# A change to a kernel

A Trainium2 kernel in Tile for eight cores. Each change is traced through the code before it is run; then its result is given, and at the end why.

## The inputs

From the reference program:

~~~python
D_MODEL = 1024
BATCH = 1
SEQ = 256
DEPTH = 2
GRID_W = 64
CTX_LEN = 256
HEAD_DIM = 64
A_Q_HEADS = 16
A_KV_HEADS = 4
A_GROUP = A_Q_HEADS // A_KV_HEADS
WINDOW = 128
BLOCK = 128
B_HEADS = D_MODEL // (2 * HEAD_DIM)
N_EXPERTS = 16
N_GROUPS = 4
GROUP_SIZE = N_EXPERTS // N_GROUPS
TOP_K = 2
GROUP_SCORE_K = 2
D_EXPERT = D_MODEL // 2
ROPE_THETA = 10000.0
N_A_LAYERS = (DEPTH + 1) // 2
N_B_LAYERS = DEPTH // 2
DEEPNORM_ALPHA = (2 * DEPTH) ** 0.25
DEEPNORM_BETA = (8 * DEPTH) ** -0.25
LN_EPS = 1e-6
SUBLN_EPS = 1e-5
NEG_INF = -1e30
ATTN_SCALE = HEAD_DIM ** -0.5
kernel_name = "hybrid_swa_diffattn_sharedrouter_moe_dit"
F32 = jnp.float32
_drawn_inputs = setup_float32
def setup_float32(seed: int = 0) -> dict:
    key = jax.random.key(0)
    ks = jax.random.split(key, 22)
    def nrm(k, shape, scale):
        return jax.random.normal(k, shape, F32) * scale
    D = D_MODEL
    qa = A_Q_HEADS * HEAD_DIM
    kva = A_KV_HEADS * HEAD_DIM
    dq = B_HEADS * 2 * HEAD_DIM
    return {
        "x": nrm(ks[0], (BATCH, SEQ, D), 1.0),
        "c": nrm(ks[1], (BATCH, D), 1.0),
        "ctx": nrm(ks[2], (BATCH, CTX_LEN, D), 1.0),
        "c_ctx": nrm(ks[3], (D,), 1.0),
        "w_ada": nrm(ks[4], (DEPTH, D, 6 * D), 0.5 * D ** -0.5),
        "b_ada": nrm(ks[5], (DEPTH, 6 * D), 0.02),
        "wqkv_a": nrm(ks[6], (N_A_LAYERS, D, qa + 2 * kva), D ** -0.5),
        "wo_a": nrm(ks[7], (N_A_LAYERS, qa, D), qa ** -0.5 * DEEPNORM_BETA),
        "sink_a": nrm(ks[8], (N_A_LAYERS, A_Q_HEADS), 0.5),
        "wqkv_b": nrm(ks[9], (N_B_LAYERS, D, 3 * dq), D ** -0.5),
        "wo_b": nrm(ks[10], (N_B_LAYERS, dq, D), dq ** -0.5 * DEEPNORM_BETA),
        "lambda_b": nrm(ks[11], (N_B_LAYERS, 4, HEAD_DIM), 0.1),
        "subln_b": 1.0 + nrm(ks[12], (N_B_LAYERS, 2 * HEAD_DIM), 0.02),
        "ln_attn_g": 1.0 + nrm(ks[13], (DEPTH, D), 0.02),
        "ln_attn_b": nrm(ks[14], (DEPTH, D), 0.02),
        "ln_ffn_g": 1.0 + nrm(ks[15], (DEPTH, D), 0.02),
        "ln_ffn_b": nrm(ks[16], (DEPTH, D), 0.02),
        "w_router": nrm(ks[17], (D, N_EXPERTS), D ** -0.5),
        "router_bias": nrm(ks[18], (N_EXPERTS,), 0.01),
        "w_gate": nrm(ks[19], (DEPTH, N_EXPERTS, D, D_EXPERT), D ** -0.5),
        "w_up": nrm(ks[20], (DEPTH, N_EXPERTS, D, D_EXPERT), D ** -0.5),
        "w_down": nrm(ks[21], (DEPTH, N_EXPERTS, D_EXPERT, D), D_EXPERT ** -0.5 * DEEPNORM_BETA),
    }
def setup_float32(seed=0):
    import zlib
    import numpy as np
    out = dict(_drawn_inputs(seed))
    spreads = {}
    factors = {'b_ada': 3.048,
     'sink_a': 43.319,
     'lambda_b': 5.329,
     'subln_b': 113.424,
     'router_bias': 2.817}
    for name, (base, spread) in spreads.items():
        noise = np.random.default_rng([zlib.crc32(name.encode()), seed]).standard_normal(out[name].shape)
        drawn = base * np.exp(spread * noise) if base else spread * noise
        out[name] = __import__('jax').numpy.asarray(drawn.astype(out[name].dtype))
    for name, factor in factors.items():
        out[name] = (out[name] * factor).astype(out[name].dtype)
    return out
def setup_inputs():
    return {k: jnp.asarray(v).astype(jnp.bfloat16) for k, v in setup_float32(0).items()}
~~~

## The kernel

This version passes the check below. Parts that the changes do not touch are left out, as marked.

~~~python
import math
import numpy as np
import ml_dtypes
import concourse.bass as bass
from concourse import mybir
BF = mybir.dt.bfloat16
F32 = mybir.dt.float32
ALU = mybir.AluOpType
ACTF = mybir.ActivationFunctionType
AX = mybir.AxisListType
GROUPS = [list(range(8))]
ALL = ("core_a", "core_b", "hbm")
ALPHA = 4.0 ** 0.25
LN_EPS = 1e-6
SUBLN_EPS = 1e-5
LAM_INIT = 0.8 - 0.6 * math.exp(-0.3)
SCALE = 0.125
NOSYNC = mybir.DependencyInfo(mybir.DependencyClass.NoSync, mybir.DependencyReason.DATA)
SYNC = mybir.DependencyInfo(mybir.DependencyClass.Sync, mybir.DependencyReason.DATA)
def input_shard_spec():
    return {
        "c": (None, ALL),
        "c_ctx": (ALL,),
        "w_ada": (None, ALL, None),
        "w_gate": (None, ALL, None, None),
        "w_up": (None, ALL, None, None),
        "w_down": (None, ALL, None, None),
    }
def _tables():
    bf = ml_dtypes.bfloat16
    d = np.arange(128) % 64
    i = d % 32
    f = i % 16
    inv = 10000.0 ** (-(f.astype(np.float64)) / 16)
    tok = np.arange(256)
    pos = np.where((d // 32 == 0)[:, None], (tok // 64)[None], (tok % 64)[None])
    ang = pos * inv[:, None]
    sgn = np.where(i < 16, -1.0, 1.0)[:, None]
    q = np.arange(128)
    ident = np.eye(128)
    swap = np.zeros((128, 128))
    swap[q ^ 16, q] = 1
    upper = (q[:, None] < q[None, :]).astype(float)
    m0 = np.where(q[None, :] <= q[:, None], 0.0, -1e30)
    m1 = np.where(q[None, :] >= q[:, None], 0.0, -1e30)
    iota1 = np.broadcast_to(np.arange(1, 257)[None], (128, 256))
    cols = [ident, swap, np.cos(ang), sgn * np.sin(ang), upper, np.ones((128, 128)),
            np.full((128, 128), 1 / 1024), m0, m1, iota1]
    sel = np.zeros((128, 4, 128))
    for t in range(4):
        sel[t, t] = 1
    return np.concatenate(cols, axis=1).astype(bf), -sel.reshape(128, 512).astype(bf)
def kernel(tc, ins, outs):
    nc = tc.nc
    P = 128
    out = outs[0]
    eng = {"n": 0}
    with tc.sbuf_pool(name="sb", bufs=1) as sb, tc.sbuf_pool(name="wk", bufs=2) as wk, \
            tc.psum_pool(name="pp", bufs=8) as pp:
        def ps(shape, dtype=F32):
            return pp.tile(shape, dtype, name="ps", tag="ps")
        def T(name, shape, dtype=BF, tag=None):
            return sb.tile(shape, dtype, name=name, tag=tag or name)
        def W(name, shape, dtype=BF):
            return wk.tile(shape, dtype, name=name, tag=name)
        def evac(o, i):
            eng["n"] += 1
            if eng["n"] % 2:
                nc.scalar.copy(o, i)
            else:
                nc.vector.tensor_copy(o, i)
        def bcast(o, i, stream, **pat):
            with tc.collective(replica_groups=GROUPS, shared_outs=[o], sems=1, stream=stream) as cc:
                (recv,) = cc.sems
                cc.remote_dma_broadcast_einops(o, i, remote_sem=recv, **pat)
                cc.wait_inc(recv, 16, acquire=[o])
        window = [None]
        def load(dst, src):
            d = nc.sync.dma_start(dst, src)
            if window[0] is not None:
                tc.add_manual_dep(d.ins, window[0].ins.name, SYNC, reason="load window")
            return d
        def over(ap, axis, shape):
            return ap.unsqueeze(axis).to_broadcast(shape)
        pid = nc.partition_id()
        def after(late, early, info=NOSYNC):
            tc.add_manual_dep(late.ins, early.ins.name, info, reason="order")
        zz = T("zz", [P, 512])
        nc.vector.memset(zz[:], 0.0)
        zt1 = T("zt1", [P, 1], F32)
        cT, cst = T("cT", [P, 2]), T("cst", [P, 13 * 128])
        tables = _tables()
        table, table2 = nc.inline_tensor(tables[0], name="tables"), nc.inline_tensor(tables[1], name="tables2")
        tb = nc.scalar.preload_act_table_set("natural_log_exp_and_others")
        nc.sync.dma_start(cT[:, 0:1], ins["c"][0].rearrange("(p o) -> p o", o=1))
        ld = nc.scalar.dma_start(cT[:, 1:2], ins["c_ctx"][:].rearrange("(p o) -> p o", o=1))
        after(ld, tb)
        nc.scalar.activation(zt1[:], zz[:, 0:1], ACTF.Exp)
        def warm(n, cols=512):
            w = ps([P, 512])
            for _ in range(n):
                nc.tensor.matmul(w[:, 0:cols], zz[:, 0:128], zz[:, 0:cols], start=True, stop=True)
        warm(9)
        wadas = [T("wada%d" % l, [P, 6144]) for l in range(2)]
        load(wadas[0][:, 0:2048], ins["w_ada"][0, :, 0:2048])
        ld = nc.scalar.dma_start(cst[:, 0:768], table[:, 0:768])
        sink = T("sink", [P, 2])
        k = lambda n, m=1: cst[:, n * 128:(n + m) * 128]
        ident, swap, cosT, sinT, upper, ones, onesD = k(0), k(1), k(2, 2), k(4, 2), k(6), k(7), k(8)
        masks = [k(9), k(10)]
        iota1 = k(11, 2)
        selt = T("selt", [P, 4, 128])
        bada = T("bada", [96, P])
# ... lines 114 to 127 left out
        wg = [[T("wg%d%d" % (l, e), [P, 8, 512], tag="wg%d" % e) for e in range(2)] for l in range(2)]
        wu = [[T("wu%d%d" % (l, e), [P, 8, 512], tag="wo0%d" % e if l else None) for e in range(2)] for l in range(2)]
        wd = [[T("wd%d%d" % (l, e), [P, 4, 1024], tag="wada%d" % e if l else None) for e in range(2)] for l in range(2)]
        wb = T("wb", [P, 8, 3, 128])
        wqkv_b = ins["wqkv_b"][0].rearrange("(c p) f -> p c f", p=P)
        def load_wo(l, src):
            for n in range(2):
                load(wo[l][n][:], src[n * 512:(n + 1) * 512, :].rearrange("(c p) f -> p c f", p=P))
        def load_ex(dst, src):
            load(dst[:], src.rearrange("(c p) f -> p c f", p=P))
# ... lines 138 to 166 left out
        def mods_send(name, l, s0, s1, send=True):
            n = s1 - s0
            pm = ps([P, n, 2])
            for s in range(n):
                mm = nc.tensor.matmul(pm[:, s, :], wadas[l][:, (s0 + s) * 128:(s0 + s + 1) * 128], sc[:], start=True, stop=True)
                if s == n // 2:
                    cp = mm
            if not send:
                return lambda: mods_bcast(name, n, pm)
            return mods_bcast(name, n, pm), cp
        def mods_bcast(name, n, pm):
            part = T(name + "p", [P, n * 2])
            parts[name] = nc.scalar.copy(part[:], pm[:].rearrange("p s a -> p (s a)"))
            every = T(name + "e", [P, 8, n * 2], tag={"m0": "nr2", "m1": "nr1", "m2": "m2e"}[name])
            bcast(every[:], part[:], name, repeat="R p f -> S p R f")
            return every
        def mods_sum(every, l, s0, s1):
            n = s1 - s0
            red = ps([P, n, 2])
            for r in range(8):
                mm = nc.tensor.matmul(red[:].rearrange("p s a -> p (s a)"), ident, every[:, r, :], start=r == 0, stop=r == 7)
            nc.vector.tensor_tensor(modT[:, l, s0:s1, :], red[:], over(badaT[:, l, s0:s1], 2, [P, n, 2]), op=ALU.add)
            return mm
        e0, window[0] = mods_send("m0", 0, 0, 16)
        warm(3)
# ... lines 192 to 194 left out
        def x_banks(a):
            banks = {}
            for g in xgroups[a]:
                b = ps([P, len(g), 2, 128], BF)
                for n, c in enumerate(g):
                    banks[c] = b[:, n]
            return banks
        xps = [x_banks(0), None]
        pe = [None]
        def line(f, *a, **kw):
            i = f(*a, **kw)
            if pe[0] is not None:
                after(i, pe[0])
            pe[0] = i
            return i
        def x_transposes(bs, cs=corder):
            for c in cs:
                for b in bs:
                    mm = line(nc.tensor.transpose, xps[b // 2][c][:, b % 2, :], xr[:, b, c * 128:(c + 1) * 128], ident)
        x_transposes((0, 1), corder[:4])
        pb = ps([P, 128], BF)
        line(nc.tensor.transpose, pb[:, 0:96], bada[:], ident[0:96, 0:96])
        nc.vector.tensor_copy(badaT[:].rearrange("p l s -> p (l s)"), pb[:, 0:96])
# ... lines 218 to 227 left out
        def modulate(a):
            for c in corder:
# ... lines 230 to 233 left out
                if w:
                    mi = nc.scalar.activation(dst, src, ACTF.Identity, scale=s_, bias=b_)
                else:
                    mi = nc.vector.tensor_scalar(dst, src, s_, b_, op0=ALU.mult, op1=ALU.add)
                if mlast[w] is not None:
                    after(mi, mlast[w])
                mlast[w] = mi
        axl = T("axl", [P, 8, 2, 32])
        HS = [slice(0, 64), slice(64, 128)]
        def rope(dsts, src, tag, mid=None):
# ... lines 244 to 246 left out
            t = nc.vector.tensor_tensor(t2[:], src, cosT, op=ALU.mult)
            after(t, mlast[0])
            if mid:
                after(mid(), t)
            t = nc.vector.tensor_tensor(t1[:], p[:], sinT, op=ALU.mult)
            after(t, mlast[0])
            for h, d in dsts:
                mlast[0] = nc.vector.tensor_tensor(d, t1[h], t2[h], op=ALU.add)
            return mlast[0]
        def max_rows(name, mcol):
            p = ps([4, P], BF)
            nc.tensor.transpose(p[:], mcol, ident)
            m = mrows[name]
            nc.vector.tensor_copy(m[0:4], p[:])
            return m
        qA, qB = T("qA", [P, 2, 512]), T("qB", [P, 2, 256])
        nc.gpsimd.memset(qA[:], 0.0)
# ... lines 264 to 268 left out
        def qk(n, t0):
            d = ps([P, 256])
            for c in corder:
                line(nc.tensor.matmul, d[:], (wq, wkk)[n][:, c, :], hT[:, c, t0:t0 + 256], start=c == corder[0], stop=c == corder[-1])
            return d
        kT, raw = T("kT", [P, 512]), T("raw", [P, 2, 256])
        def row_max(name, tiles):
            mx, mb = T(name + "x", [P, 4], F32), T(name + "b", [P, 2, 2])
            for t, n, s in tiles:
                after(nc.vector.tensor_reduce(mx[:, t:t + n], s, axis=AX.X, op=ALU.max), mlast[0])
            mlast[0] = nc.vector.tensor_tensor(mb[:], mx[:].rearrange("p (h q) -> p h q", h=2), over(sink8[:], 2, [P, 2, 2]), op=ALU.max)
            return mb
        esi = []
        def sink_rows(name, mb):
            p = ps([4, P], BF)
            line(nc.tensor.transpose, p[:], mb[:].rearrange("p h q -> p (h q)"), ident)
            m = mrows[name]
            if name == "mlm":
                nc.scalar.copy(m[0:4], p[:])
            else:
                nc.vector.tensor_copy(m[0:4], p[:])
            ed, es = T(name + "d", [P, 2, 2], F32), T(name + "e", [P, 4], F32)
            nc.gpsimd.tensor_tensor(ed[:], over(sink8[:], 2, [P, 2, 2]), mb[:], op=ALU.subtract)
            esi.append(nc.scalar.activation(es[:], ed[:].rearrange("p h q -> p (h q)"), ACTF.Exp, scale=SCALE))
            return m, es
        oT = T("oT", [P, 8, 2, 32])
        def scores_t(a, kbs):
            sts = []
            for kb in kbs:
                st = ps([P, 2, 2, 128])
                line(nc.tensor.matmul, st[:].rearrange("p h q t -> p h (q t)"), kT[:, kb * 128:(kb + 1) * 128],
                                 qA[:, :, a * 256:a * 256 + 256], start=True, stop=False)
                for h in range(2):
                    if a == 0 and kb < 2:
                        line(nc.tensor.matmul, st[:, h, 1 - kb, :], masks[1 - kb], ident, start=False, stop=False)
                sts.append((kb, st))
            return sts
        def probs(sts, m, a):
            pTb = T("pT%d" % a, [P, len(sts), 4, 128], tag="yo" if a else "xg")
            ptiles = []
            for kb, st in sts:
                for t in range(4):
                    line(nc.tensor.matmul, st[:, t // 2, t % 2, :], selt[:, t, :], m[:], start=False, stop=t == 3)
                pT = pTb[:, len(ptiles)]
                after(nc.scalar.activation(pT.rearrange("p t q -> p (t q)"), st[:].rearrange("p h q t -> p (h q t)"), ACTF.Exp, scale=SCALE), esi[-1])
                ptiles.append((kb, pT))
            return ptiles
        def weigh(name, ptiles, es):
            o = ps([P, 4, 65])
            for t in range(4):
                for n, (kb, pT) in enumerate(ptiles):
                    line(nc.tensor.matmul, o[:, t, :], pT[:, t, :], vA[:, kb, :], start=n == 0, stop=n == len(ptiles) - 1)
            den, on = T(name + "dn", [P, 4], F32), T(name + "on", [P, 2, 2, 64])
            nc.vector.tensor_tensor(den[:], o[:, :, 64], es[:], op=ALU.add)
            nc.vector.reciprocal(den[:], den[:])
            nc.vector.tensor_tensor(on[:].rearrange("p q h d -> p h q d"), o[:, :, 0:64].rearrange("p (h q) d -> p h q d", h=2),
                                    over(den[:].rearrange("p (h q) -> p h q", h=2), 3, [P, 2, 2, 64]), op=ALU.mult)
            return on
        def emit(on, a):
            tp = ps([P, 2, 128], BF)
            for qb in range(2):
                nc.tensor.transpose(tp[:, qb, :], on[:, qb].rearrange("p h d -> p (h d)"), ident)
            if a:
                nc.scalar.copy(oT[:, :, a, :], tp[:].rearrange("p q (s t) -> p (q s) t", t=32))
            else:
                nc.vector.tensor_copy(oT[:, :, a, :], tp[:].rearrange("p q (s t) -> p (q s) t", t=32))
# ... lines 335 to 346 left out
        def project_v(bs):
            for b in bs:
                for c in range(8):
                    line(nc.tensor.matmul, vps[:, b, :], hT[:, c, b * 128:(b + 1) * 128], wv[:, c, :], start=c == 0, stop=c == 7)
# ... lines 351 to 358 left out
        tiles, ctiles = [], []
        for h in range(2):
            for qb in range(2):
# ... lines 362 to 364 left out
                line(nc.tensor.matmul, s[:, cut * 128:(cut + 1) * 128], ident, masks[qb], start=False, stop=True)
                tiles.append((2 * h + qb, 1, s[:]))
        mbl = row_max("ml", tiles)
        qc = qk(0, 256)
        for h in range(2):
            nc.scalar.copy(qA[HS[h], h, 256:512], qc[HS[h], :])
        stl = scores_t(0, (2, 3))
        for h in range(2):
            s = ps([P, 2, 256])
            for qb in range(2):
                line(nc.tensor.matmul, s[:, qb, :], qA[:, h, 256 + qb * 128:384 + qb * 128], kT[:, 256:512], start=True, stop=True)
            ctiles.append((2 * h, 2, s[:]))
        mbc = row_max("mc", ctiles)
        ml, el = sink_rows("mlm", mbl)
# ... lines 379 to 395 left out
        load(wu[0][0][:, 0:4], wu00[:, 0:4])
        xop = ps([P, 8, 64], BF)
        for c in range(8):
            nc.tensor.transpose(xop[:, c, :], xo[:, c * 128:(c + 1) * 128], ident[0:64, 0:64])
        nc.scalar.activation(axl[:].rearrange("p c a t -> p c (a t)"), xop[:], ACTF.Copy, scale=ALPHA)
        pb2 = ps([P, 128], BF)
        nc.tensor.transpose(pb2[:, 0:65], prm[0:65, :], ident[0:65, 0:65])
        nc.vector.tensor_copy(prmT[:].rearrange("p a l c -> p (a l c)"), pb2[:, 0:64])
        nc.vector.tensor_scalar(gsub[:], pb2[:, 64:65], 1.0 - LAM_INIT, None, op0=ALU.mult)
        warm(5)
        def affine(name, which, l, ml, s):
            g, b = prmT[:, which, l, :], prmT[:, which + 1, l, :]
            A, B = T(name + "A", [P, 8, 2], F32), T(name + "B", [P, 8, 2], F32)
            nc.vector.tensor_tensor(A[:], scp[:, ml, s], over(g, 2, [P, 8, 2]), op=ALU.mult)
            nc.vector.tensor_tensor(B[:], scp[:, ml, s], over(b, 2, [P, 8, 2]), op=ALU.mult)
            sh = modT[:, ml, 24 * s:24 * s + 8, :]
            nc.vector.tensor_tensor(B[:], B[:], sh, op=ALU.add)
            return A, B
        aff, ex = [], []
        def expand(n):
            na = (2, 2, 1)[n]
            r = []
            for i in range(2):
                t = T("ax%d%d" % (n, i), [P, 8, na, 32], tag="ax%d%d" % (n % 2, i))
                nc.gpsimd.tensor_copy(t[:], over(aff[n][i][:, :, 0:na], 3, [P, 8, na, 32]))
                r.append(t[:].rearrange("p c a t -> p c (a t)"))
            return r
        def vectors0():
            mods_sum(e1, 0, 16, 48)
            nc.vector.tensor_scalar(scp[:, 0, 1], modT[:, 0, 32:40, :], 1.0, None, op0=ALU.add)
            aff.append(affine("f0", 0, 0, 0, 1))
            ex.append(expand(0))
        late_mods = []
        def vectors1():
            mods_sum(late_mods[0], 1, 0, 48)
            nc.vector.tensor_scalar(scp[:, 1, 0], modT[:, 1, 8:16, :], 1.0, None, op0=ALU.add)
            nc.vector.tensor_scalar(scp[:, 1, 1], modT[:, 1, 32:40, :], 1.0, None, op0=ALU.add)
            aff.extend([affine("f1", 2, 0, 1, 0), affine("f2", 0, 1, 1, 1)])
            ex.append(expand(1))
        aprm = T("aprm", [P, 4, 2, 8], F32)
        nc.vector.tensor_scalar(aprm[:], prmT[:], ALPHA, None, op0=ALU.mult)
        def rsqrt(x_, o):
            nc.scalar.activation(x_, x_, ACTF.Ln)
            nc.scalar.activation(o, x_, ACTF.Exp, scale=-0.5)
        def post_ln(name, delta, gate_s, l, na, A, emit_half, which):
# ... lines 441 to 457 left out
            mean, msq, rstd = T("mean", [P, nt]), T("msq", [P, nt], F32), T("rstd", [P, nt], F32)
            nc.scalar.copy(mean[:], stm[:])
            nc.scalar.activation(msq[:], stm[:], ACTF.Square)
            zc = T(name + "c", [P, 8, nt], tag="zc")
# ... lines 462 to 473 left out
            def residual(after):
                ax = axl[:, :, 0:na, :].rearrange("p c a t -> p c (a t)")
                t1, t2 = T("nr1", [P, 8, nt], tag="nr1"), T("nr2", [P, 8, nt], tag="nr2")
                i1 = nc.gpsimd.tensor_tensor(t1[:], zc[:], over(rb16[:], 1, [P, 8, nt]), op=ALU.mult)
                tc.add_manual_dep(i1.ins, after.ins.name, SYNC, reason="keep Pool free")
                nc.gpsimd.tensor_tensor(t2[:], t1[:], over(aprm[:, which, l, :], 2, [P, 8, nt]), op=ALU.mult)
                nc.gpsimd.tensor_tensor(ax, t2[:], over(aprm[:, which + 1, l, :], 2, [P, 8, nt]), op=ALU.add)
            return residual
        def project(l, o_all, nt, between=None):
            r_ = []
            for h in range(2):
                p = ps([P, 4, nt])
                for c in range(4):
                    for r in range(8):
                        mm = nc.tensor.matmul(p[:, c, :], wo[l][r // 4][:, r % 4, (4 * h + c) * 128:(4 * h + c + 1) * 128], o_all[:, r, :],
                                              start=r == 0, stop=r == 7)
                r_.append(p)
                if between and not h:
                    between()
            warm(2)
            return r_
        ENG = mybir.EngineType
        widths = [nc.tensor.shape_register(e) for e in range(2)]
# ... lines 497 to 502 left out
        for t in ths:
            nc.gpsimd.memset(t[:], 0.0)
        late = T("late", [P, 2], F32)
        nc.gpsimd.memset(late[0:96], 0.0)
        nc.gpsimd.memset(late[96:128], 1.0)
        def moe(l, na, ln):
            nt = na * 32
            J = nt // 16
            nm = "L%d" % l
            CAP = 160 if l == 0 else 256
            OV = CAP - 128
            hrow = T(nm + "hrow", [nt, 2, 512], tag="hrow")
            hall = T(nm + "hall", [P, 2, J, 512], tag="b1")
            lg = ps([64, 16])
            tps = [ps([64, 4, 128], BF), ps([64, 4, 128], BF)]
            def send_rows(h):
                (nc.scalar.copy if h else nc.vector.tensor_copy)(hrow[:, h], tps[h][0:nt].rearrange("t c f -> t (c f)"))
                bcast(hall[:, h], hrow[:, h], nm + "h%d" % h, repeat="R (p j) f -> S (R p) j f", sizes={"j": J})
            def rows(h, o):
                def logits():
                    for c in range(4 * h, 4 * h + 4):
                        nc.tensor.matmul(lg[0:nt, :], o[:, c, :], wr[:, c, :], start=c == 0, stop=c == 7)
                if h:
                    logits()
                for c in range(4):
                    nc.tensor.transpose(tps[h][0:nt, c, :], o[:, 4 * h + c, :], ident)
                if not h:
                    logits()
                    send_rows(0)
# ... lines 532 to 535 left out
            if l == 0:
                warm(12, 208)
                m2_send = mods_send("m2", 1, 0, 48, send=False)
                warm(13, 208)
            else:
                warm(14)
            nc.vector.tensor_scalar(tn[0:nt], tn[0:nt], 1.0, None, op0=ALU.add)
# ... lines 543 to 562 left out
            gsend = nc.vector.reciprocal(wrec[0:nt], wsum[0:nt])
            gates = T(nm + "gates", [nt, 16])
            nc.vector.tensor_scalar(gates[:], ws[0:nt].rearrange("t g q -> t (g q)"), wrec[0:nt], None, op0=ALU.mult)
            gall = T(nm + "gall", [P, J, 2])
            bcast(gall[:], gates[:], nm + "g", rearrange="R (p j) (S e) -> S (R p) j e", sizes={"j": J})
            mk = T(nm + "mk", [P, J, 2])
            window[0] = mki = nc.vector.tensor_scalar(mk[:], gall[:], 0.0, None, op0=ALU.is_gt)
            if l == 0:
                window[0] = gsend
                load(wu[0][0][:, 4:8], wu00[:, 4:8])
                load_ex(wg[0][1], ins["w_gate"][0, 1])
                load_ex(wu[0][1], ins["w_up"][0, 1])
                load_ex(wd[0][0], ins["w_down"][0, 0])
                load_ex(wd[0][1], ins["w_down"][0, 1])
                for n in range(3):
                    load(wb[:, :, n, :], wqkv_b[:, :, bass.ds(sp_pid * 128 + n * 1024, 128)])
                load_wo(1, ins["wo_b"][0])
            cn = ps([1, 2])
            for j in range(J):
                nc.tensor.matmul(cn[:], ones[:, 0:1], mk[:, j, :], start=j == 0, stop=j == J - 1)
            pos = ps([P, J, 2])
            nc.tensor.matmul(pos[:], upper, mk[:], start=True, stop=J == 1)
            for d in range(1, J):
                nc.tensor.matmul(pos[:, d:J, :], ones, mk[:, 0:J - d, :], start=False, stop=d == J - 1)
            warm(4)
            if l == 0:
                late_mods.append(m2_send())
                after(parts["m2"], mki, SYNC)
            pm = W("pm" + nm, [P, J, 2], F32)
            cni = T(nm + "cni", [1, 8], mybir.dt.int32)
            cw = T(nm + "cw", [1, 2], F32)
            nc.vector.tensor_scalar(cni[:, 0:2], cn[:], 1.0, float(CAP), op0=ALU.max, op1=ALU.min)
            nc.vector.tensor_reduce(cni[:, 7:8], cni[:, 0:2], axis=AX.X, op=ALU.max)
            nc.vector.tensor_reduce(cni[:, 6:7], cn[:], axis=AX.X, op=ALU.max)
            nc.vector.tensor_scalar(cw[:], cn[:], 128.5, 255.0, op0=ALU.is_gt, op1=ALU.mult)
            nc.gpsimd.tensor_scalar(cni[:, 2:4], cw[:], 1.0, None, op0=ALU.add)
            pmi = nc.vector.scalar_tensor_tensor(pm[:], pos[:], 1.0, mk[:], op0=ALU.add, op1=ALU.mult)
            pk = T(nm + "pk", [P, J, 2, CAP], tag="pk")
            for j in range(J):
                for e in range(2):
                    en = nc.gpsimd if J == 4 and (j, e) in ((3, 1),) else nc.vector
                    en.tensor_scalar(pk[:, j, e, :], iota1[:, 0:CAP], pm[:, j, e:e + 1], None, op0=ALU.is_equal)
            if l == 0:
                N = 128 * J
                roomA, roomB = T(nm + "roomA", [P, 6144], tag="wada0"), T(nm + "roomB", [P, 6144], tag="wada1")
                ext = roomA[:, 0:8 * N].rearrange("p (c n) -> p c n", c=8)
                gbc, gr = roomA[:, 8 * N:9 * N].rearrange("p (j q) -> p j q", j=J), roomA[:, 9 * N:10 * N]
                xT, acx = roomB[:, 0:8 * N].rearrange("p (c n) -> p c n", c=8), roomB[:, 8 * N:12 * N].rearrange("p (m n) -> p m n", m=4)
                nc.gpsimd.memset(ext[:, :, 0:1], 0.0)
                nc.tensor.move_shape([wext], [[(1, 1)]])
                def past_cap(e):
                    with tc.If(longest > CAP):
                        if e == 0:
                            for c in range(8):
                                pt = ps([P, J, 128], BF)
                                for j in range(J):
                                    nc.tensor.transpose(pt[:, j, :], hall[:, c // 4, j, c % 4 * 128:(c % 4 + 1) * 128], ident)
                                evac(xT[:, c], pt[:].rearrange("p j q -> p (j q)"))
                        for j in range(J):
                            gm_ = W("gmx", [P, 1])
                            nc.vector.scalar_tensor_tensor(gm_[:], pm[:, j, e:e + 1], CAP + 0.5, gall[:, j, e:e + 1], op0=ALU.is_gt, op1=ALU.mult)
                            nc.vector.tensor_copy(gbc[:, j], gm_[:].to_broadcast([P, 128]))
                        pr = ps([P, J, 128])
                        for j in range(J):
                            nc.tensor.matmul(pr[:, j], gbc[:, j], ident, start=True, stop=True)
                        nc.scalar.copy(gr, pr[:].rearrange("p j q -> p (j q)"))
                        for m in range(4):
                            pg, pu = ps([P, N]), ps([P, N])
                            for d, w in ((pg, wg), (pu, wu)):
                                for c in range(8):
                                    nc.tensor.matmul(d[:], w[l][e][:, c, m * 128:(m + 1) * 128], xT[:, c], start=c == 0, stop=c == 7)
                            for n in range(0, N, 256):
                                v_ = lambda t: t.rearrange("p (i n) -> p i n", i=2)
                                silu_mult(ths[n // 256], v_(pg[:, n:n + 256]), v_(pu[:, n:n + 256]), v_(acx[:, m, n:n + 256]), 128, None)
                        for c in range(8):
                            py = ps([P, N])
                            for m in range(4):
                                nc.tensor.matmul(py[:], wd[l][e][:, m, c * 128:(c + 1) * 128], acx[:, m], start=m == 0, stop=m == 3)
                            dst = ext[:, c].rearrange("p (q j) -> p j q", j=J)
                            o_, y_, g_ = dst, py[:].rearrange("p (j q) -> p j q", j=J), gr.rearrange("p (j q) -> p j q", j=J)
                            if e == 1:
                                o_ = xT[:, c].rearrange("p (j q) -> p j q", j=J)
                            nc.vector.tensor_tensor(o_, y_, g_, op=ALU.mult)
                            if e == 1:
                                nc.vector.tensor_tensor(dst, dst, o_, op=ALU.add)
                        nc.tensor.move_shape([wext], [[(1, N)]])
            def silu_mult(th, pg, pu, o, n, e):
                th = th[:, :, 0:n]
                a = (lambda t: t) if e is None else (lambda t: t.shape_from_register(pairs[e]))
                nc.scalar.activation(a(th), a(pg), ACTF.Exp, scale=-1.0)
                nc.scalar.activation(a(th), a(th), ACTF.Ln, bias=1.0)
                nc.scalar.activation(a(th), a(th), ACTF.Exp, scale=-1.0)
                nc.vector.tensor_tensor(th, th, pg, op=ALU.mult)
                nc.vector.tensor_tensor(o, th, pu, op=ALU.mult)
            acts = [T(nm + "act%d" % e, [P, 4, CAP], tag="act%d" % e) for e in range(2)]
            why = "the vector engine has clamped them"
            regs = lambda a, b, en, lo, hi: nc.values_load_multi_w_load_instructions(
                cni[:, a:b], engines=en, min_val=lo, max_val=hi, skip_runtime_bounds_check_because=why)[1]
            xg = T(nm + "xg", [P, 8, 2, CAP], tag="xg")
            for ch in range(2):
                px = [ps([P, 2, CAP]) for _ in range(4)]
                for j in range(J):
                    for i in range(4):
                        o_, r_ = px[i][:], pk[:, j]
                        if (ch, j, i) == (0, 1, 0):
                            w_ = regs(0, 2, [ENG.PE], 1, CAP) + regs(7, 8, [ENG.PE], 1, CAP)
                            nc.tensor.move_shape([widths[0], widths[1], wboth], [[(1, w_[0])], [(1, w_[1])], [(1, w_[2]), (CAP, 2)]])
                        if j:
                            o_, r_ = o_.shape_from_register(wboth), r_.shape_from_register(wboth)
                        nc.tensor.matmul(o_, hall[:, ch, j, i * 128:(i + 1) * 128], r_, start=j == 0, stop=j == J - 1)
                for i in range(4):
                    evac(xg[:, 4 * ch + i], px[i][:])
            residual(pmi)
            v_ = regs(2, 4, [ENG.PE], 1, 256)
            for e in range(2):
                nc.tensor.move_shape([wover[e], wdown[e]], [[(1, v_[e])], [(1, v_[e]), (256, 2)]])
            na_ = regs(0, 2, [ENG.Activation], 1, CAP)
            for e in range(2):
                nc.scalar.move_shape([pairs[e]], [[(1, na_[e]), (256, 2)]])
            gs = ps([P, 4])
            for e in range(2):
                for j in range(J):
                    nc.tensor.matmul(gs[:, e:e + 1], pk[:, j, e, 0:128], gall[:, j, e:e + 1], start=j == 0, stop=j == J - 1)
            for e in range(2):
                for j in range(J):
                    nc.tensor.matmul(gs[:, 2 + e:3 + e], pk[:, j, e, CAP - 128:CAP], gall[:, j, e:e + 1], start=j == 0, stop=j == J - 1)
            tqs = [ps([P, J, 128], BF) for _ in range(4)]
            for e in range(4):
                for j in range(J):
                    nc.tensor.transpose(tqs[e][:, j, :], pk[:, j, e % 2, 0:128] if e < 2 else pk[:, j, e % 2, CAP - 128:CAP], ident)
            if l == 0:
                (longest,) = regs(6, 7, [ENG.PE, ENG.DVE, ENG.Activation], 0, 128 * J)
                past_cap(0)
            gsl = T(nm + "gsl", [P, 4], F32)
            nc.vector.tensor_copy(gsl[:, 0:2], gs[:, 0:2])
            if l == 0:
                nc.vector.tensor_tensor(gsl[:, 2:4], gs[:, 2:4], late[:], op=ALU.mult)
            else:
                nc.vector.tensor_copy(gsl[:, 2:4], gs[:, 2:4])
            pkT = T(nm + "pkT", [P, 4, P, J], tag="pkT")
            for e in range(4):
                evac(pkT[:, e].rearrange("s q j -> s j q"), tqs[e][:])
            def up(e, mp):
                pg, pu = ps([P, 2, 256]), ps([P, 2, 256])
                for d, w in ((pg, wg), (pu, wu)):
                    for i in range(2):
                        m = 2 * mp + i
                        for c in range(8):
                            o_, r_ = d[:, i, 0:CAP], xg[:, c, e, :]
                            if c:
                                o_, r_ = o_.shape_from_register(widths[e]), r_.shape_from_register(widths[e])
                            nc.tensor.matmul(o_, w[l][e][:, c, m * 128:(m + 1) * 128], r_, start=c == 0, stop=c == 7)
                silu_mult(ths[mp], pg[:, :, 0:CAP], pu[:, :, 0:CAP], acts[e][:, 2 * mp:2 * mp + 2], CAP, e)
            ysb = T(nm + "ysb", [P, 2, 1024], tag="ysb")
            def down(e):
                for hf in range(2):
                    py = ps([P, 512])
                    for m in range(4):
                        nc.tensor.matmul(py[:], acts[e][:, m, 0:128], wd[l][e][:, m, hf * 512:(hf + 1) * 512], start=m == 0, stop=m == 3)
                    if hf:
                        nc.scalar.activation(ysb[:, e, hf * 512:(hf + 1) * 512], py[:], ACTF.Copy, scale=gsl[:, e:e + 1])
                    else:
                        nc.vector.tensor_scalar(ysb[:, e, hf * 512:(hf + 1) * 512], py[:], gsl[:, e:e + 1], None, op0=ALU.mult)
            up(0, 0)
            up(0, 1)
            up(1, 0)
            down(0)
            up(1, 1)
            yo = T(nm + "yo", [P, 2, 1024], tag="yo")
            def down_over(e):
                for hf in range(2):
                    py = ps([P, 2, 256])
                    for m in range(4):
                        o_, r_ = py[:], wd[l][e][:, m, hf * 512:(hf + 1) * 512].rearrange("p (a n) -> p a n", a=2)
                        if m:
                            o_, r_ = o_.shape_from_register(wdown[e]), r_.shape_from_register(wdown[e])
                        nc.tensor.matmul(o_, acts[e][:, m, CAP - 128:CAP], r_, start=m == 0, stop=m == 3)
                    src, dst = py[:].rearrange("p a n -> p (a n)"), yo[:, e, hf * 512:(hf + 1) * 512]
                    if hf:
                        nc.scalar.activation(dst, src, ACTF.Copy, scale=gsl[:, 2 + e:3 + e])
                    else:
                        nc.vector.tensor_scalar(dst, src, gsl[:, 2 + e:3 + e], None, op0=ALU.mult)
            down_over(0)
            down_over(1)
            down(1)
            if l == 0:
                past_cap(1)
            rcvs = []
            sndb, rcvb = T(nm + "snd", [P, 2, 8, 4, nt], tag="b2"), T(nm + "rcv", [P, 2, 8, 4 * nt], tag="b3")
            def scat(p, c, e):
                y_ = ysb[:, e] if e < 2 else yo[:, e - 2]
                rhs, o_ = (t.rearrange("p (a n) -> p a n", a=2 - l) for t in
                           (pkT[:, e].rearrange("s q j -> s (q j)"), p[:].rearrange("p s t -> p (s t)")))
                if e >= 2:
                    wo_ = (wdown, wover)[l][e - 2]
                    rhs, o_ = rhs.shape_from_register(wo_), o_.shape_from_register(wo_)
                nc.tensor.matmul(o_, y_[:, c * 128:(c + 1) * 128], rhs, start=e == 0, stop=l == 1 and e == 3)
            for h in range(2):
                snd = sndb[:, h]
                pp4 = [ps([P, 8, nt]) for _ in range(4)]
                for i in range(4):
                    for e in range(2):
                        scat(pp4[i], 4 * h + i, e)
                for i in range(4):
                    for e in (2, 3):
                        scat(pp4[i], 4 * h + i, e)
                    if l == 0:
                        nc.tensor.matmul(pp4[i][:].rearrange("p s t -> p (s t)").shape_from_register(wext), ident,
                                         ext[:, 4 * h + i].shape_from_register(wext), start=False, stop=True)
                    evac(snd[:, :, i, :], pp4[i][:])
                rcv = rcvb[:, h]
                bcast(rcv, snd.rearrange("p s c t -> p s (c t)"), nm + "y%d" % h, rearrange="R p S f -> S p R f")
                rcvs.append(rcv)
            if l == 0:
                vectors1()
            res = []
            for h in range(2):
                p = ps([P, 4, nt])
                for r in range(8):
                    mm = nc.tensor.matmul(p[:].rearrange("p c t -> p (c t)"), ident, rcvs[h][:, r, :], start=r == 0, stop=r == 7)
                    if h == r == 0:
                        window[0] = mm
                res.append(p)
            if l == 0:
                for e in range(2):
                    load_ex(wu[1][e], ins["w_up"][1, e])
            warm(3)
            return res
        p0 = project(0, oA, 64, vectors0)
        p1 = moe(0, 2, lambda rows: post_ln("n0", p0, 2, 0, 2, ex[0], rows, 0))
        ex.append(expand(2))
        hB = T("hB", [P, 8, 8, 64], tag="b1")
        def send_h(h, o):
            bcast(hB[:, 4 * h:4 * h + 4], o[:, 4 * h:4 * h + 4, :], "hB%d" % h, repeat="R p c t -> S p c R t")
# ... lines 797 to 799 left out
        def qkv(b, h):
            d, n, t0 = banks[b]
            for c in range(4 * h, 4 * h + 4):
                mm = nc.tensor.matmul(d[:], wb[:, c, n, :], hB[:, c, :, t0:t0 + 32], start=c == 0, stop=c == 7)
            return mm
        for h in range(2):
            for b in range(3):
# ... lines 807 to 812 left out
        kT, raw = T("kTb", [P, 512], tag="kT"), T("rawb", [P, 2, 256], tag="raw")
        nc.scalar.copy(raw[:, 0], qp[:])
        nc.vector.tensor_copy(raw[:, 1], kp[:])
        rp = ps([P, 2, 256])
        rmm = [nc.tensor.matmul(rp[:, n], swap, raw[:, n], start=True, stop=True) for n in range(2)]
        for h in range(2):
            after(qkv(3, h), rmm[1])
        t1, t2 = T("rb1", [P, 2, 256], tag="zq"), T("rb2", [P, 2, 256], tag="z")
        nc.vector.tensor_tensor(t2[:], raw[:], over(cosT, 1, [P, 2, 256]), op=ALU.mult)
# ... lines 822 to 825 left out
        roped = nc.vector.tensor_tensor(kT[:, 0:256], t1[:, 1], t2[:, 1], op=ALU.add)
        nc.scalar.copy(kT[:, 256:512], kc[:])
        vTs = T("vTs", [P, 512])
        nc.scalar.copy(vTs[:, 0:256], vl[:])
        mx, mb = T("mxb", [P, 4], F32), T("mbb", [P, 4])
        for m in range(2):
# ... lines 832 to 835 left out
        for h in range(2):
            after(qkv(4, h), smm)
        nc.scalar.copy(vTs[:, 256:512], vc[:])
        nc.vector.tensor_copy(mb[:], mx[:])
        vB = T("vB", [P, 4, 129], tag="yos")
        nc.gpsimd.memset(vB[:, :, 128:129], 1.0)
        sts = []
        for kb in range(4):
            st = ps([P, 2, 2, 128])
            nc.tensor.matmul(st[:].rearrange("p m q t -> p m (q t)"), kT[:, kb * 128:(kb + 1) * 128], qB[:], start=True, stop=False)
            sts.append(st)
        vtt = ps([P, 4, 128], BF)
        for b in range(4):
            after(nc.tensor.transpose(vtt[:, b, :], vTs[:, b * 128:(b + 1) * 128], ident), smm)
        nc.scalar.copy(vB[:, :, 0:128], vtt[:])
        lam = T("lam", [P, 1], F32)
        lt, le = T("lt", [P, 2, 64], F32), T("le", [P, 2], F32)
        lm = nc.gpsimd.tensor_tensor(lt[:], lamb[:, 0:4:2, :], lamb[:, 1:4:2, :], op=ALU.mult)
        after(lm, roped, SYNC)
        for n in range(2):
            ltj = T("ltj", [P, 64], F32)
# ... lines 857 to 862 left out
        for i in range(2):
            t = T("fx%d" % i, [P, 8, 32])
            nc.gpsimd.tensor_copy(t[:], over(prmT[:, 2 + i, 1, :], 2, [P, 8, 32]))
            fx.append(t[:])
        mr = max_rows("mrb", mb[:])
        ptiles = []
        pTb = T("pTb", [P, 4, 4, 128], tag="xg")
        for kb, st in enumerate(sts):
# ... lines 871 to 873 left out
            nc.scalar.activation(pT.rearrange("p t q -> p (t q)"), st[:].rearrange("p m q t -> p (m q t)"), ACTF.Exp, scale=SCALE)
            ptiles.append(pT)
        o = [ps([P, 129]) for t in range(4)]
        for kb in range(4):
# ... lines 878 to 880 left out
        u, osq, on = T("oo", [P, 2, 128], F32, tag="zt"), T("osq", [P, 128], tag="zq"), T("onb", [P, 2, 128])
        d0 = T("d0b", [P, 2], F32)
        tp = ps([P, 2, 128], BF)
        for qb in range(2):
            q_ = slice(qb, qb + 1)
            nc.vector.reciprocal(r1[:, q_], o[2 + qb][:, 128:129])
            nc.vector.scalar_tensor_tensor(rl[:, q_], o[qb][:, 128:129], lam[:], r1[:, q_], op0=ALU.mult, op1=ALU.mult)
            nc.scalar.copy(d0[:, q_], o[qb][:, 128:129])
            nc.scalar.activation(ep[:, q_], d0[:, q_], ACTF.Square, scale=SUBLN_EPS ** 0.5)
        u1 = T("u1b", [P, 2, 128], F32, tag="zc")
# ... lines 891 to 907 left out
        orow = T("orow", [32, 1024], tag="hrow")
        tps = [ps([32, 4, 128], BF), ps([32, 4, 128], BF)]
        def last(h, o):
            for c in range(4):
                nc.tensor.transpose(tps[h][:, c, :], o[:, 4 * h + c, :], ident)
            (nc.vector.tensor_copy if h else nc.scalar.copy)(orow[:, h * 512:(h + 1) * 512], tps[h][:].rearrange("t c f -> t (c f)"))
        post_ln("n3", p3, 5, 1, 1, fx, last, None)
        oall = T("oall", [P, 2, 1024], tag="b2")
# ... lines 916 to 918 left out
~~~

## The check

Each version is built for the chip and then run in the instruction-level simulator with its race detector on. The run must end, and the outputs must be finite and agree with the reference within bounds. A version can fail by a data race, a semaphore race, a deadlock, NaN or inf, wrong values, a read of memory that it has not written, or a refusal by the build. The simulator fills memory that was never written with NaN and refuses most reads of bytes that still belong to an earlier tile. Tile gives a tile its slot at its first write; tiles of one tag take their slots in the order in which the code first writes them, while other ready work may be reordered; a deadlock over slots is found when the kernel is built.

## Change 1, to the kernel above

~~~diff
--- before.py
+++ after.py
@@ -66,9 +66,8 @@
         def evac(o, i):
             eng["n"] += 1
             if eng["n"] % 2:
-                nc.scalar.copy(o, i)
-            else:
-                nc.vector.tensor_copy(o, i)
+                return nc.scalar.copy(o, i)
+            return nc.vector.tensor_copy(o, i)
         def bcast(o, i, stream, **pat):
             with tc.collective(replica_groups=GROUPS, shared_outs=[o], sems=1, stream=stream) as cc:
                 (recv,) = cc.sems
@@ -612,9 +611,10 @@
                 nc.tensor.move_shape([wext], [[(1, 1)]])
                 def past_cap(e):
                     with tc.If(longest > CAP):
+                        pA, pB = ps([P, N]), ps([P, N])
                         if e == 0:
+                            pt = ps([P, J, 128], BF)
                             for c in range(8):
-                                pt = ps([P, J, 128], BF)
                                 for j in range(J):
                                     nc.tensor.transpose(pt[:, j, :], hall[:, c // 4, j, c % 4 * 128:(c % 4 + 1) * 128], ident)
                                 evac(xT[:, c], pt[:].rearrange("p j q -> p (j q)"))
@@ -622,12 +622,12 @@
                             gm_ = W("gmx", [P, 1])
                             nc.vector.scalar_tensor_tensor(gm_[:], pm[:, j, e:e + 1], CAP + 0.5, gall[:, j, e:e + 1], op0=ALU.is_gt, op1=ALU.mult)
                             nc.vector.tensor_copy(gbc[:, j], gm_[:].to_broadcast([P, 128]))
-                        pr = ps([P, J, 128])
+                        pr = pA[:].rearrange("p (j q) -> p j q", j=J)
                         for j in range(J):
                             nc.tensor.matmul(pr[:, j], gbc[:, j], ident, start=True, stop=True)
-                        nc.scalar.copy(gr, pr[:].rearrange("p j q -> p (j q)"))
+                        nc.scalar.copy(gr, pA[:])
                         for m in range(4):
-                            pg, pu = ps([P, N]), ps([P, N])
+                            pg, pu = pA, pB
                             for d, w in ((pg, wg), (pu, wu)):
                                 for c in range(8):
                                     nc.tensor.matmul(d[:], w[l][e][:, c, m * 128:(m + 1) * 128], xT[:, c], start=c == 0, stop=c == 7)
@@ -635,7 +635,7 @@
                                 v_ = lambda t: t.rearrange("p (i n) -> p i n", i=2)
                                 silu_mult(ths[n // 256], v_(pg[:, n:n + 256]), v_(pu[:, n:n + 256]), v_(acx[:, m, n:n + 256]), 128, None)
                         for c in range(8):
-                            py = ps([P, N])
+                            py = (pA, pB)[c % 2]
                             for m in range(4):
                                 nc.tensor.matmul(py[:], wd[l][e][:, m, c * 128:(c + 1) * 128], acx[:, m], start=m == 0, stop=m == 3)
                             dst = ext[:, c].rearrange("p (q j) -> p j q", j=J)
@@ -693,15 +693,6 @@
             if l == 0:
                 (longest,) = regs(6, 7, [ENG.PE, ENG.DVE, ENG.Activation], 0, 128 * J)
                 past_cap(0)
-            gsl = T(nm + "gsl", [P, 4], F32)
-            nc.vector.tensor_copy(gsl[:, 0:2], gs[:, 0:2])
-            if l == 0:
-                nc.vector.tensor_tensor(gsl[:, 2:4], gs[:, 2:4], late[:], op=ALU.mult)
-            else:
-                nc.vector.tensor_copy(gsl[:, 2:4], gs[:, 2:4])
-            pkT = T(nm + "pkT", [P, 4, P, J], tag="pkT")
-            for e in range(4):
-                evac(pkT[:, e].rearrange("s q j -> s j q"), tqs[e][:])
             def up(e, mp):
                 pg, pu = ps([P, 2, 256]), ps([P, 2, 256])
                 for d, w in ((pg, wg), (pu, wu)):
@@ -711,7 +702,7 @@
                             o_, r_ = d[:, i, 0:CAP], xg[:, c, e, :]
                             if c:
                                 o_, r_ = o_.shape_from_register(widths[e]), r_.shape_from_register(widths[e])
-                            nc.tensor.matmul(o_, w[l][e][:, c, m * 128:(m + 1) * 128], r_, start=c == 0, stop=c == 7)
+                            first.append(nc.tensor.matmul(o_, w[l][e][:, c, m * 128:(m + 1) * 128], r_, start=c == 0, stop=c == 7))
                 silu_mult(ths[mp], pg[:, :, 0:CAP], pu[:, :, 0:CAP], acts[e][:, 2 * mp:2 * mp + 2], CAP, e)
             ysb = T(nm + "ysb", [P, 2, 1024], tag="ysb")
             def down(e):
@@ -723,7 +714,17 @@
                         nc.scalar.activation(ysb[:, e, hf * 512:(hf + 1) * 512], py[:], ACTF.Copy, scale=gsl[:, e:e + 1])
                     else:
                         nc.vector.tensor_scalar(ysb[:, e, hf * 512:(hf + 1) * 512], py[:], gsl[:, e:e + 1], None, op0=ALU.mult)
+            first = []
             up(0, 0)
+            gsl = T(nm + "gsl", [P, 4], F32)
+            after(nc.vector.tensor_copy(gsl[:, 0:2], gs[:, 0:2]), first[0], SYNC)
+            if l == 0:
+                after(nc.vector.tensor_tensor(gsl[:, 2:4], gs[:, 2:4], late[:], op=ALU.mult), first[0], SYNC)
+            else:
+                nc.vector.tensor_copy(gsl[:, 2:4], gs[:, 2:4])
+            pkT = T(nm + "pkT", [P, 4, P, J], tag="pkT")
+            for e in range(4):
+                after(evac(pkT[:, e].rearrange("s q j -> s j q"), tqs[e][:]), first[0], SYNC)
             up(0, 1)
             up(1, 0)
             down(0)
~~~

### Trace

1. The hunks, in the diff's order.
 - `evac` now returns its instruction; the engine choice by `eng["n"]` stays.
 - `past_cap`: `pA, pB = ps([P, N]), ps([P, N])` at the head of the If, tag "ps".
 - `pt` moves out of the loop over `c`: one bank, written eight times.
 - `pr` becomes a view of `pA`, and `gr` is copied from `pA[:]`.
 - `pg, pu = pA, pB` for all four `m`.
 - `py = (pA, pB)[c % 2]` for eight `c`.
 - The `gsl` and `pkT` block is removed from after `past_cap(0)`.
 - The matmuls of `up` are appended to `first`.
 - The `gsl` and `pkT` block returns after `up(0, 0)`, with SYNC edges from `first[0]` on all but the layer 1 write of `gsl[:, 2:4]`.

2. `evac`. With `n` odd the scalar engine copies, else the vector engine, as before. Call order in layer 0 is 8 for `xg`, 8 in `past_cap(0)`, 4 for `pkT`, then 8 for `snd`. `up` makes no `evac` call, so the move leaves the parities alone. In `past_cap(0)` the trace-time calls happen whatever the run-time condition is. Older callers ignore the return value, and `after` takes `.ins` of it, as it already does for `nc.scalar.activation` and `nc.vector.tensor_reduce`.

3. Shapes of the new tiles. In layer 0 `na = 2`, `nt = 64`, `J = 4`, `N = 512`. `pA` holds 512 fp32 = 2048 bytes, exactly one bank. `pt` holds 4 x 128 bf16 = 1024 bytes, padded to a bank. The view `pA[:].rearrange("p (j q) -> p j q", j=J)` gives [128, 4, 128]; `pr[:, 3]` covers columns 384 to 511. `gr` is `roomA[:, 9 * N:10 * N]`, 512 wide, matching `pA[:]`. Legal throughout: the PE writes, ACT and DVE read.

4. Do the slots suffice inside `past_cap(0)`? The tag has 8. `gs` and four `tqs` were written and their readers have SYNC edges from `first[0]`, which comes after the If, so 5 are held. The four `px` of each `ch` have been read by `evac`; `cn` by the `cni` and `cw` lines; `pos` by `pmi`; the m2 `pm` by `parts["m2"]`. Inside the If, `pt`, `pA` and `pB` are wanted: 5 + 3 = 8. It fits with nothing to spare. A ninth live tile would have to come from left-out lines. The printed consumers of `lg` and `tps` precede the gate chain: `tps[0]` and `tps[1]` go to `send_rows`, and the routing that leads to `gates`, hence to `mk`, uses the logits. The deciding reads of `lg` are in left-out lines, but they feed `gates`, which every `pk` depends on, so none can come after the If.

5. First-write order inside the If. Calls are `pA`, `pB`, `pt`; first writes are `pt` (transposes), `pA` (the `pr` matmul), `pB` (`pu` at m = 0). Slots go by first write, so the order of the calls is harmless. With e = 1 there is no `pt`, and only two slots are wanted; `gs` and `tqs` have been released by their copies by then, and the `py` tiles of `down_over` and `down(1)` by theirs, all earlier in the code.

6. Reuse of `pt`. For c = 0 four transposes write, then `evac` reads all 512 columns into `xT[:, 0]`. At c = 1 the PE writes the same bank while ACT or DVE may still read. Is anything between them? The tile is the same, so the dependency tracking makes the write wait for the read; c = 4 and c = 7 repeat it. Each transpose writes its own 128 columns and does not accumulate, so cleared written-bits cost nothing. Time is lost, not data.

7. Reuse of `pA` and `pB`. Four `pr` matmuls with start=True cover disjoint columns, each a complete group. ACT copies `pA` to `gr`. Then m = 0 starts with `start=c == 0` over the full 512 columns: a write after that read, tracked on one tile. In the code the group for `pA` runs c = 0..7 and ends before the group for `pB`, in another bank. `silu_mult` reads `pg` on ACT (Exp) and DVE (mult), and `pu` on DVE, for n = 0 and 256. At m = 1 the first matmul into `pA` must wait for both engines' reads of either half; m = 3 is alike.

8. Could ACT on `pA[:, 256:512]` collide with DVE on `pA[:, 0:256]`? The Trainium skill (PSUM — Partial Sum Buffer) says two engines in one bank and quadrant collide even when both only read. Tile's bank tracking serialises a same-bank pair within a tensor, and `pA` is one tensor. Closed by that.

9. The `py` loop. c = 0 uses `pA`, whose last readers were the m = 3 silu; c = 1 uses `pB`; c = 2 writes `pA` after DVE's `tensor_tensor(o_, y_, g_)` for c = 0; c = 7 uses `pB`. Each group of four matmuls opens with start=True over the whole bank. `py[:]` works on a tile as before. The values are unchanged, including `dst` for e = 1.

10. Names after the move. `up` appends to `first`, a closure name of `moe`; `first = []` stands before `up(0, 0)`. `down` reads `gsl`, assigned before `down(0)`. `scat` reads `pkT`, far later. `after` inside `moe` is the outer function; only `residual` has a parameter of that name. `moe` runs twice and `first` is fresh each time. `first[0]` is the matmul with i = 0, c = 0 of `pg`, on the PE.

11. Does the SYNC edge close a cycle? `first[0]` needs `xg`, `wg[l][0]` and a slot for `pg`. `gs` and `tqs` now hold 5 slots until after `first[0]`, since their releases depend on it. Once the If is over its three slots are free, so `pg` takes the sixth and `pu` the seventh. `first[0]` needs nothing from `gsl` or `pkT`. In layer 1 there is no If: the four `px` of ch = 1 must leave by their `evac`s, which do not wait for `first[0]`; again 5 + 2.

12. The next demand: `up(0, 1)` wants two tiles, 7 + 2 = 9. One is free; the other comes from `gs`, from a `tqs`, or from `pg` after `silu_mult`. The silu chain needs `ths`, `pairs[0]` and `acts`, none tied to `pkT`. The `gs` copies on DVE and the `evac`s on ACT and DVE stand behind silu work in code order, which itself needs only the PE's `up(0, 0)`. No ring forms, whichever of them goes first.

13. Contents on the later read. `gs` is complete before the If, which writes none of its bank: its slot stays held. `late` is set by memset. The layer 1 `gsl[:, 2:4]` copy lacks the extra edge but keeps its data dependency on `gs`. `pkT` at layer 1 reuses its tag only after layer 0's `scat` matmuls have read it. `pk` readers are unaffected.

14. Semaphores: the removed block carried no explicit wait, no collective and no window. Its new edges join instructions that both lie outside the If, and Tile makes the waits. SBUF grows by nothing.

15. Weighing: no fault emerged. The riskiest point is the full set of eight PSUM slots in `past_cap(0)` together with `gs` and `tqs` being held until `first[0]`; it closes because `pA, pB = ps([P, N]), ps([P, N])` plus one hoisted `pt` make exactly three, and `up(0, 0)` then needs only two. The residual doubt is a deadlock over slots from a tile in unprinted lines. The forecast is a pass.

Verdict before the run: it passes the check (chance of passing: 86 in 100).

### Result

The version passed the check.

## Why change 1 passed

A near version deadlocked:

~~~text
concourse.bass_interp.DeadlockException: Deadlock detected!
Tile hB_1877 (needed by I-1932, InstRemoteDMABroadcastHostgenTriggerAnt from kernel.py::72) is waiting for a slot of tag 'b1' of pool 'sb' (bufs=1); all of that tag's slots are held by L0hall_715.
Tile ps_1126 (needed by I-1125, BassTileConditionalBlock from kernel.py::613) is waiting for a slot of tag 'ps' (without tag= or offset=, a tile's tag is its name) of pool 'pp' (bufs=8); only 5 of that tag's slots are held (by ps_1083, ps_1100, ps_1101, ps_1102, ps_1103), but this control-flow block can't start until as many are free as its body uses.
[cut]
~~~

From that version to this one:

~~~diff
--- before.py
+++ after.py
@@ -612,7 +612,8 @@
                 def past_cap(e):
                     with tc.If(longest > CAP):
+                        pA, pB = ps([P, N]), ps([P, N])
                         if e == 0:
+                            pt = ps([P, J, 128], BF)
                             for c in range(8):
-                                pt = ps([P, J, 128], BF)
                                 for j in range(J):
                                     nc.tensor.transpose(pt[:, j, :], hall[:, c // 4, j, c % 4 * 128:(c % 4 + 1) * 128], ident)
@@ -622,10 +623,10 @@
                             nc.vector.scalar_tensor_tensor(gm_[:], pm[:, j, e:e + 1], CAP + 0.5, gall[:, j, e:e + 1], op0=ALU.is_gt, op1=ALU.mult)
                             nc.vector.tensor_copy(gbc[:, j], gm_[:].to_broadcast([P, 128]))
-                        pr = ps([P, J, 128])
+                        pr = pA[:].rearrange("p (j q) -> p j q", j=J)
                         for j in range(J):
                             nc.tensor.matmul(pr[:, j], gbc[:, j], ident, start=True, stop=True)
-                        nc.scalar.copy(gr, pr[:].rearrange("p j q -> p (j q)"))
+                        nc.scalar.copy(gr, pA[:])
                         for m in range(4):
-                            pg, pu = ps([P, N]), ps([P, N])
+                            pg, pu = pA, pB
                             for d, w in ((pg, wg), (pu, wu)):
                                 for c in range(8):
@@ -635,5 +636,5 @@
                                 silu_mult(ths[n // 256], v_(pg[:, n:n + 256]), v_(pu[:, n:n + 256]), v_(acx[:, m, n:n + 256]), 128, None)
                         for c in range(8):
-                            py = ps([P, N])
+                            py = (pA, pB)[c % 2]
                             for m in range(4):
                                 nc.tensor.matmul(py[:], wd[l][e][:, m, c * 128:(c + 1) * 128], acx[:, m], start=m == 0, stop=m == 3)
~~~

The slots of tag `ps` could most easily have broken. At `past_cap(0)`, `gs` and the four `tqs` hold 5 of 8. Their readers, the `gsl` copies and the `evac`s into `pkT`, now carry SYNC edges from `first[0]`, a matmul of `up(0, 0)` behind the If. It is the first write of `pg`, a `ps` tile that the code writes after the tiles of the If, and tiles of one tag are first written in code order. So none of the five can be released before the block. The body must therefore fit in 3 slots.

`pA, pB = ps([P, N]), ps([P, N])` and the single `pt` before the loop over `c` ask for exactly 3, and 5 + 3 = 8. `pr`, `pg`, `pu` and `py` all reuse `pA` and `pB`.

The near version made 8 `pt`, 1 `pr`, 8 `pg` and `pu` and 8 `py` calls, 25 in all. Its message gives the rule: the block "can't start until as many are free as its body uses". With 5 held, likely `gs` and `tqs`, the 3 free were too few; the exact demand is not printed. The `b1` wait for `hB` behind `L0hall` likely follows, since `hall` is read inside that block.

The kernel before the change had many tiles in the body too, but its `gsl` and `pkT` copies had no edge from `first[0]` and could empty the five banks first. Reuse of `pA`, `pB` and `pt` is ordered by Tile's dependency tracking on each tile.

The trace in hindsight. Step 4 decided it: 5 held plus 3 wanted makes 8, and the message confirms the 5. Step 11 supplied the other half, that the five stay held until `first[0]` and that `first[0]` needs none of their copies. Neither step stated that the block starts only when as many slots are free as its body uses; the message adds this, and the count of 3 stands. Step 4 leaned on left-out lines for the reads of `lg`; the build settles that no ninth live tile exists there. The doubt left in step 15, a slot deadlock from unprinted lines, is settled too. The bank sharing of steps 6 to 9 rests on Tile's serialising; on the chip it is not run.

To carry over. When readers of PSUM tiles are tied behind an instruction that can only come after a `tc.If` (here by the first-write order of tag `ps`), add the slots of that tag which those tiles still hold to the slots that the other tiles of the whole If body use, since the block starts only when as many are free as its body uses; the sum must stay within `bufs`.
